# A change to a kernel

A Trainium2 kernel in raw Bass. Each change is traced through the code before it is run; then its result is given, and at the end why.

## The inputs

From the reference program:

~~~python
D_MODEL = 1024
BATCH = 1
SEQ = 1024
DEPTH = 2
DEC_BATCH = 8
DEC_SEQ = 8
PAST_LEN = 2048
PAGE_SIZE = 128
N_A = DEPTH // 2
N_B = DEPTH - N_A
D_RNN = D_MODEL
N_LRU_BLOCKS = 4
LRU_BW = D_RNN // N_LRU_BLOCKS
CONV_W = 4
C_GATE = 8.0
N_HEADS = 16
N_KV_HEADS = 4
HEAD_DIM = 64
GROUP = N_HEADS // N_KV_HEADS
WINDOW = 128
ATTN_BLOCK = WINDOW
N_BUCKETS = 32
MAX_DISTANCE = 128
D_FF = 3 * D_MODEL
FFN_CONV_W = 3
EPS = 1e-6
NEG_INF = -1e30
kernel_name = "yoco_rglru_swa_sink_convffn_step"
~~~

The reference program's inputs, by name, type and shape:

~~~text
x_prompt: float32 [1, 1024, 1024]
x_sample: float32 [8, 8, 1024]
state_lru_h: float32 [1, 8, 1024]
state_lru_conv: float32 [1, 8, 3, 1024]
state_ffn_conv: float32 [2, 8, 2, 3072]
cache_k_win: float32 [8, 128, 4, 64]
cache_v_win: float32 [8, 128, 4, 64]
a_norm: float32 [1, 1024]
a_w_in: float32 [1, 1024, 2048]
a_conv_w: float32 [1, 4, 1024]
a_conv_b: float32 [1, 1024]
a_gate_r_w: float32 [1, 4, 256, 256]
a_gate_r_b: float32 [1, 1024]
a_gate_i_w: float32 [1, 4, 256, 256]
a_gate_i_b: float32 [1, 1024]
a_lambda: float32 [1, 1024]
a_w_out: float32 [1, 1024, 1024]
kv_norm: float32 [1024]
w_kv: float32 [1024, 512]
b_kv: float32 [512]
k_norm: float32 [64]
b_norm: float32 [1, 1024]
w_q: float32 [1, 1024, 1024]
b_q: float32 [1, 1024]
q_norm: float32 [1, 64]
sinks: float32 [1, 16]
w_o: float32 [1, 1024, 1024]
b_o: float32 [1, 1024]
rel_bias: float32 [32, 16]
f_norm: float32 [2, 1024]
f_w_up: float32 [2, 1024, 6144]
f_conv_w: float32 [2, 3, 3072]
f_conv_b: float32 [2, 3072]
f_w_down: float32 [2, 3072, 1024]
~~~

## The kernel

This version passes the check below. Parts that the changes do not touch are left out, as marked.

~~~python
from contextlib import ExitStack
import numpy as np
import concourse.bass as bass
from concourse import mybir
P = 128
F32 = mybir.dt.float32
F32R = mybir.dt.float32r
ACT = mybir.ActivationFunctionType
ALU = mybir.AluOpType
AX_X = mybir.AxisListType.X
ds = bass.ds
D = 1024
SEQ = 1024
DEC_B = 8
DEC_T = 8
NS = DEC_B * DEC_T
T = SEQ + NS
KD = D // P
# ... lines 19 to 21 left out
FT = D_FF // P
FFN_W = 3
HEADS = 16
KV_HEADS = 4
HD = 64
WIN = 128
# ... lines 28 to 35 left out
FB = 6
# ... lines 37 to 46 left out
HT = T // 2
# ... lines 48 to 53 left out
KB = WIN + 1
# ... lines 55 to 60 left out
NFROW = 40
F_W, F_B, F_S = 0, 3, 4
class Tally:
    def __init__(self, eng, sem):
        self.eng, self.sem, self.at = eng, sem, 0
    def mark(self, ins):
        ins.then_inc(self.sem, 1)
        self.at = self.at + 1
    def settle(self):
        self.eng.wait_ge(self.sem, self.at)
# ... lines 71 to 73 left out
def build(nc, A):
    with ExitStack() as ctx:
        def sem(name):
            return ctx.enter_context(nc.semaphore(name))
        base = (nc.sbuf_base + 63) // 64 * 64
        top = [base]
        def at(name, shape, dt, offset):
            return nc.alloc_sbuf_tensor_at(name, shape, dt, offset=offset)
# ... lines 82 to 94 left out
        reg_w = top[0]
# ... lines 96 to 98 left out
        convin = take("convin", [P, 1120], F32)
# ... lines 100 to 107 left out
        fcol = take("fcol", [P, FT, NFROW], F32)
# ... lines 109 to 141 left out
        bias = at("bias", [P, HEADS, 2 * WIN], F32, reg_x)
# ... lines 143 to 162 left out
        rawu = [at("rawu0", [P, 2, 2, 4, P], F32, reg_w), at("rawu1", [P, 2, 2, 4, P], F32, reg_x + 4 * row)]
        slot_a = at("slot_a", [P, 2, 4, P], F32R, reg_w + 2 * KD * P * 4)
        slot_c = at("slot_c", [P, 2, 4, P], F32R, reg_w + 3 * KD * P * 4)
        slot_b = at("slot_b", [P, 2, 4, P], F32R, reg_w + 4 * KD * P * 4)
        wsum = at("wsum", [P, 2, 4, P], F32, reg_w + 5 * KD * P * 4)
# ... lines 168 to 170 left out
        def combo_tile(name, layer, offset):
            return at(f"{name}_{layer}", [P, 2, 4, HT], F32R, offset)
        combos = [{"B11": combo_tile("b11", v, early[v]), "T1": combo_tile("t1c", v, early[v] + 4 * row),
                   "B21": combo_tile("b21", v, early[v] + 8 * row), "B22": combo_tile("b22", v, late[v]),
# ... lines 175 to 181 stand in the diff
        def arena(name, layer, shape, dt, region, first):
            return at(f"{name}_{layer}", shape, dt, region[layer] + first * row)
        ring = [[arena(f"ring{r}", v, [P, 2, 3, HT], F32R, early, 3 * r) for r in range(4)] for v in range(2)]
# ... lines 185 to 189 left out
        part_sums = [t1, t2, sum_rest, convin]
# ... lines 191 to 232 left out
        hist_ready = sem("hist_ready")
        conv_done = sem("conv_done")
        stash_done = sem("stash_done")
        gelu_done = sem("gelu_done")
# ... lines 237 to 241 left out
        unit_raw = [sem(f"unit_raw{s}") for s in range(2)]
# ... lines 243 to 247 left out
        c11_out = sem("c11_out")
        u2_made = sem("u2_made")
        c12_made = sem("c12_made")
        c12_scaled = sem("c12_scaled")
        u3_made = sem("u3_made")
        c21_made = sem("c21_made")
        c22_made = sem("c22_made")
        ye_made = sem("ye_made")
# ... lines 256 to 261 stand in the diff
        h_lo = sem("h_lo")
        xc_hi = sem("xc_hi")
        xc_lo = sem("xc_lo")
# ... lines 265 to 334 left out
        def sp_view(buf, hist):
            w = SEQ + hist
            return buf[:, 0:w], buf[:, w:w + DEC_B * (DEC_T + hist)].rearrange("p (b t) -> p b t", b=DEC_B)
# ... lines 338 to 346 left out
        def root_scratch(m, last=False):
# ... lines 348 to 350 left out
        def requests(ap):
            return ap.rearrange("p (b t) -> p b t", b=DEC_B)
# ... lines 353 to 372 left out
        NP = len(PRODUCTS)
# ... lines 374 to 379 left out
        SB = NFB - 1
        DOWN = ("B11", "B21", "T1", "B22", "T2", "T3", "T4")
        NQ = 4 * NP
# ... lines 383 to 385 left out
        NCM = 4 * (KD // 2) + 4 * SB
# ... lines 387 to 389 left out
        def unit_no(layer, u):
            return FT * layer + u
# ... lines 392 to 401 left out
        def steps_done(layer, b, j, p):
            return ups_done(layer) + NQ * b + 4 * j + p + 1
        def down_combo_at(layer, b, name):
            return NC_ * layer + NCU + NP * b + DOWN.index(name) + 1
        def down_made_at(layer, b, name):
            return NCM * layer + 4 * (KD // 2) + 4 * b + ("T1", "T3", "T2", "T4").index(name) + 1
        def down_sum_at(layer, b, kind, p):
# ... lines 409 to 415 stand in the diff
            if copied_out(b, j):
                return p_copied, NCOPY * layer + 2 * FT + (4 if j == 5 else 0) + p + 1
# ... lines 418 to 431 stand in the diff
            half = slice(HT, T) if name in ("B22", "T2", "T3") else slice(0, HT)
            if name == "B11" and b == 0:
                return first_rows[:, :, half]
            return (part1 if name in ("B11", "T1", "T3") else part2)[layer][:, :, half]
        def pair_group(p):
            return group(PAIR_GROUP[p])
        def pair_sum(p, part):
            return part_sums[p][:, part * HT:(part + 1) * HT]
# ... lines 440 to 459 left out
        P1S, P5S, U2S, U3S = t1[:, 0:HT], t1[:, HT:T], t2[:, 0:HT], t2[:, HT:T]
        C12S = y[:, 0:HT]
        def hidden_row(par):
            return x[:, 6 + par, :]
        def weight_source(par, first, j):
# ... lines 465 to 467 left out
                return rawu[par][:, 1, 1, :, :]
            if j == 1 and first:
# ... lines 470 to 476 stand in the diff
            if tt >= FB * SB:
                return last_rows[layer][:, tt - FB * SB, :]
# ... lines 479 to 626 left out
        def _(eng):
# ... lines 628 to 726 left out
            def unit_load(layer, u):
# ... lines 728 to 731 left out
                elif u == 1:
                    eng.wait_ge(c_lo, combo_at(layer, "T4", "all"))
# ... lines 734 to 736 left out
                for s in range(2):
                    src = w_cols(A["f_w_up"][layer], s * D_FF + u * P).rearrange("p (i e) n -> p i e n", e=2)
                    for e in range(2):
                        eng.dma_start(rawu[par][:, s, e, :, :], src[:, :, e, :]).then_inc(unit_raw[par], 16)
            def ffn(layer, n0):
                down = A["f_w_down"][layer].rearrange("(k p) n -> p k n", p=P)
# ... lines 743 to 752 left out
                def stage(tt):
                    b, second = tt // FB, tt % FB >= 3
                    eng.wait_ge(h_stored, 16 * (FT * layer + tt + 1))
                    if tt >= 3:
                        eng.wait_ge(stage_in[tt % 3], staged(layer, tt - 3))
                    if tt < 3:
                        eng.wait_ge(c_lo, combo_at(layer, "T4", 3))
                    elif b == 0:
                        eng.wait_ge(prod, products_of(layer, gl) + 4)
                    elif b < SB:
                        eng.wait_ge(c_lo, down_combo_at(layer, b - 1, "T4" if second else "T3"))
                    else:
                        eng.wait_ge(prod, steps_done(layer, SB - 1, 4 if second else 3, 3))
                    eng.dma_start(stage_row(layer, tt), h_dram[:, tt, :]).then_inc(stage_in[tt % 3], 16)
                def pair_load(b, p):
                    if b > 0:
                        eng.wait_ge(w_lo, steps_done(layer, b - 1, 6, p))
                        eng.wait_ge(s_made, down_sum_at(layer, b - 1, "S3", p))
                    else:
                        eng.wait_ge(w_lo, products_of(layer, gl) if p < 2 else ups_done(layer))
# ... lines 773 to 784 stand in the diff
                        eng.wait_ge(c_made, down_made_at(layer, 0, "T3"))
                    elif k == 3:
                        eng.wait_ge(prod, ups_done(layer))
# ... lines 788 to 794 left out
                for u in range(FT):
# ... lines 796 to 799 left out
                    if u + 2 < FT:
                        unit_load(layer, u + 2)
                    if u == FT - 4:
# ... lines 803 to 812 stand in the diff
                back(7)
                for b in range(SB):
                    for tt in range(FB * (b + 1), FB * (b + 2)):
                        stage(tt)
# ... lines 817 to 938 left out
        def _(pe):
# ... lines 940 to 1282 left out
            def place_free(u):
# ... lines 1284 to 1287 left out
                kind, i, c = turns[m - 2]
# ... lines 1289 to 1356 left out
            def scores(p):
# ... lines 1358 to 1366 left out
                if b < NB:
                    k0, key = (0, (b - 1) * KB + 2) if b > 0 else (WIN - 1, 0)
# ... lines 1369 to 1411 left out
            def values(p):
# ... lines 1413 to 1418 left out
                if b < NB:
                    for h in range(0 if b > 0 else 1, 2):
                        for e in range(2):
                            h0, col = HD * e, ds((2 * a + e) * HD, HD)
# ... lines 1423 to 1425 left out
                else:
                    pe.wait_ge(cache_gap, 5)
                    pe.wait_ge(vnew_in, 16 * DEC_B)
                    for r in range(DEC_B):
                        c0 = 32 * r
                        for new in range(2):
                            for e in range(2):
                                h0, col, pt = HD * e, ds((2 * a + e) * HD, HD), pt_buffer(2 * p + e)
# ... lines 1434 to 1512 left out
        def _(act):
# ... lines 1514 to 1518 left out
            def prep(n, s, cols, phase=""):
                act.wait_ge(raw_ready[s], raw_count_at(n, phase))
                wait(act, bank_ready[3 * s + 2], n)
                act.activation(whi[s][:, 0:cols], raw[s][:, 0:cols], ACT.Copy).then_inc(hi_ready[s], 1)
# ... lines 1523 to 1548 left out
            def row_roots(c):
                for tt in range(3 * c, 3 * c + 3):
                    act.wait_ge(sq_done, tt + 1)
                for w, t0, t1_ in ((P, 3 * c, min(3 * c + 3, 8)), (NS, 8, 9))[:2 if c == 2 else 1]:
                    act.activation(in_sums[0:w, t0:t1_], in_sums[0:w, t0:t1_], ACT.Sqrt, scale=1.0 / D,
                                   bias=epst[0:w, 0:1]).then_inc(in_root, 1)
# ... lines 1555 to 1583 left out
            def evac_conv(s, n, hist, convs, stashes, buf=convin):
                gp, gs = sp_view(buf, hist)
# ... lines 1586 to 1595 left out
            def lru_block(c, first=False, last=False):
# ... lines 1597 to 1650 left out
                for m in range(2):
                    kt = 2 * c + m
                    for i, (t, (s, n, col)) in enumerate(zip(gate_tiles(c, m), gate_places(m))):
                        for ch in range(3):
# ... lines 1655 to 1657 left out
                            act.activation(t[:, chunk(ch)], bank(b, ch), ACT.Sigmoid,
                                           bias=pcol[:, ds(kt, 1), col]).then_inc(bank_free[b], 1)
# ... lines 1660 to 1741 left out
            def combo_hi(layer, name, i):
                p = 2 if i == "all" else i
                if name in ("B11", "B21", "B22"):
                    act.wait_ge(scaled, KD * layer + 2 * p + (1 if name == "B11" else 2))
                else:
                    act.wait_ge(c_made, NCM * layer + 4 * p + ("T1", "T3", "T2", "T4").index(name) + 1)
                if name in ("B22", "T2", "T3", "T4"):
                    act.wait_ge(bank_ready[5], (N_F0, N_F1)[layer])
                act.activation(combo_part(layer, name, i, 0), combo_source(name, i), ACT.Copy).then_inc(c_hi, 1)
            def weight_hi(layer, u, j):
                gu, par = unit_no(layer, u), u % 2
                if j in (0, 2, 6):
                    act.wait_ge(unit_raw[par], raw_in(layer, u))
# ... lines 1755 to 1760 left out
                elif u == 0 and j == 6:
                    act.wait_ge(c_lo, combo_at(layer, "T4", "all"))
                else:
                    act.wait_ge(prod, products_of(layer, gu) + (-3, -2, -1, 1, 2, 3, 0)[j])
                act.activation(SLOT[PRODUCTS[j][0]][:, 0, :, :], weight_source(par, u == 0, j), ACT.Copy).then_inc(w_hi, 1)
            def product_copy(layer, u, j):
                gu = unit_no(layer, u)
                act.wait_ge(prod, products_of(layer, gu) + j + 1)
                if u == 0:
                    act.wait_ge(sq_added, sq_base((1, 3)[layer]) + 3 * KD)
                wait(act, (u2_made, c22_made)[j], gu)
                act.activation(halved((P1S, P5S)[j]), group(j), ACT.Copy).then_inc(p_copied, 1)
# ... lines 1773 to 1779 stand in the diff
                else:
                    act.wait_ge(s_made, down_sum_at(layer, b, {2: "S1", 3: "S4", 4: "S2", 5: "S3"}[j], p))
                if (b, j) == (0, 0):
                    act.wait_ge(prod, products_of(layer, unit_no(layer, FT - 1)) + (5 if p < 2 else 6))
                elif (b, j) == (0, 1):
                    act.wait_ge(prod, ups_done(layer))
                else:
                    act.wait_ge(prod, steps_done(layer, b - (j == 0), (j - 1) % NP, p))
                act.activation(down_slot(b, j, p, layer)[:, 0, :, :], down_source(layer, j, p), ACT.Copy).then_inc(w_hi, 1)
            def down_combo_hi(layer, b, name):
                g = NP * b + DOWN.index(name)
                if name in ("B11", "B21", "B22"):
                    for r in range(3):
                        act.wait_ge(stage_in[r], staged(layer, FB * b + (0 if name == "B11" else 3) + r))
                else:
                    act.wait_ge(c_made, down_made_at(layer, b, name))
                if g < 4:
                    act.wait_ge(prod, products_of(layer, unit_no(layer, FT - 1)) + (1, 2, 3, 3)[g])
                else:
                    act.wait_ge(prod, steps_done(layer, (g - 4) // NP, (g - 4) % NP, 3))
                act.activation(down_combo(layer, b, name)[:, 0, :, :], down_combo_source(layer, b, name), ACT.Copy)\
                   .then_inc(c_hi, 1)
            def sum_copy(layer, j, p):
# ... lines 1803 to 1807 left out
                elif p == 3:
                    act.wait_ge(conv_done, 2 * (KD + done))
                    act.wait_ge(stash_done, KD + done)
                act.activation(halved(down_target(p, j)), pair_group(p), ACT.Copy).then_inc(p_copied, 1)
            def hidden_hi(layer, t):
                act.wait_ge(stage_in[t % 3], staged(layer, FB * SB + t))
                act.wait_ge(c_lo, down_combo_at(layer, SB - 1, "T4"))
                act.activation(hidden_big(layer)[:, t, :], last_rows[layer][:, t, :], ACT.Copy).then_inc(h_hi, 1)
            def entry(layer, n_first, phase):
# ... lines 1817 to 1819 left out
                def scale(k):
# ... lines 1821 to 1859 left out
                combo_hi(layer, "B22", 3)
                combo_hi(layer, "T2", "all")
                combo_hi(layer, "T2", 3)
# ... lines 1863 to 1865 left out
                combo_hi(layer, "T3", "all")
                combo_hi(layer, "T3", 3)
                weight_hi(layer, 0, 5)
                combo_hi(layer, "T4", "all")
                combo_hi(layer, "T4", 3)
# ... lines 1871 to 1876 stand in the diff
                act.wait_ge(fst_tr, STATE0[layer] + m + 1)
                act.activation(dst, view, ACT.Copy).then_inc(fst_cp, 1)
            def states_to_dram(layer):
# ... lines 1880 to 1888 left out
            def end_copy(m):
                act.wait_ge(tr_ready, NSET + m + 1)
                view, dst = end_out(m)
                act.activation(dst, view, ACT.Copy).then_inc(tr_act, 1)
            def ffn(layer, n0, phase):
                for u in range(1, FT):
# ... lines 1895 to 1900 left out
                    if last:
                        down_combo_hi(layer, 0, "B11")
                    product_copy(layer, u, 1)
                    weight_hi(layer, u, 4)
                    weight_hi(layer, u, 5)
# ... lines 1906 to 1940 stand in the diff
                else:
                    for i in range(KD // 2):
                        for s in range(2):
                            for c in range(3):
                                for kind, job in way_out(i, s, c):
                                    if kind == "f":
# ... lines 1947 to 1951 left out
                            if i < KD // 2 - 1:
                                prep(n0 + i + 1, s, FB * P, phase)
            ffn(0, N_F0, "")
            act.wait_ge(stash_done, KD + FT)
            def token_root(i):
                act.wait_ge(hmean, means_at(i) + 1)
                act.activation(hst[:, i % 2, :], head_sums(i), ACT.Sqrt, bias=epst[:, 0:1]).then_inc(hroot, 1)
# ... lines 1959 to 1962 left out
            def prep_out(m):
# ... lines 1964 to 1969 left out
                act.activation(dst, view, ACT.Copy).then_inc(prep_cp, 1)
# ... lines 1971 to 2115 left out
        def _(dve):
# ... lines 2117 to 2128 left out
            def prep(n, s, cols):
                dve.wait_ge(hi_ready[s], n + 1)
                dve.tensor_tensor(wlo[s][:, 0:cols], raw[s][:, 0:cols], whi[s][:, 0:cols].bitcast(F32), ALU.subtract)\
                   .then_inc(lo_ready[s], 1)
# ... lines 2133 to 2216 left out
            def conv(taps, hist, w, b, hists, free_banks, n, before, buf=convin, y=y, between=None):
                gp, gs = sp_view(buf, hist)
                before()
                for bk in free_banks:
                    dve.wait_ge(bank_free[bk], n + 1)
                dve.wait_ge(hist_ready, hists)
                yp, ys = y[:, 0:SEQ], requests(y[:, SEQ:T])
                for i in range(taps):
                    t = taps - 1 - i
                    for o, g, m in ((yp, gp[:, t:t + SEQ], "p"), (ys, gs[:, :, t:t + DEC_T], "s")):
                        if i == 0:
                            ins = dve.tensor_scalar(o, g, w(t), b, ALU.mult, ALU.add)
                        else:
                            ins = dve.scalar_tensor_tensor(o, g, w(t), o, ALU.mult, ALU.add)
                        if i < taps - 1:
                            seq.mark(ins)
                        else:
                            ins.then_inc(conv_done, 1)
                    if i == 0 and between:
                        between()
                    if i < taps - 1:
                        seq.settle()
            def lru_block(c, start, first=False, last=False):
# ... lines 2240 to 2262 left out
                def gated(m):
                    dve.wait_ge(bank_free[5 if both else 2], 4 * c + 3 + m)
                    tb = gate_tiles(c, m)[1]
                    ins = dve.tensor_tensor(tb, tb, block_input(m), ALU.mult)
# ... lines 2267 to 2353 left out
            def added(n, i, s, c, bias_col):
# ... lines 2355 to 2357 left out
                if bias_col is None:
                    ins = dve.tensor_tensor(xt, bank(b, c), xt, ALU.add)
                else:
                    ins = dve.scalar_tensor_tensor(xt, bank(b, c), pcol[:, ds(2 * i + s, 1), bias_col], xt,
# ... lines 2362 to 2399 left out
            def combo_lo(layer, name, i):
                dve.wait_ge(c_hi, combo_at(layer, name, i))
                dve.tensor_tensor(combo_part(layer, name, i, 1), combo_source(name, i), combo_part(layer, name, i, 0).bitcast(F32),
                                  ALU.subtract).then_inc(c_lo, 1)
# ... lines 2404 to 2409 left out
            def take_c11(layer, u):
                gu = unit_no(layer, u)
                dve.wait_ge(prod, products_of(layer, gu) + 3)
                dve.wait_ge(conv_done, 2 * (KD + gu))
                dve.wait_ge(stash_done, KD + gu)
                dve.tensor_tensor(halved(convin[:, FFN_W - 1:FFN_W - 1 + HT]), group(0), halved(rstd[:, 0:HT]), ALU.mult)\
                   .then_inc(c11_out, 1)
            def make_u2(layer, u):
# ... lines 2418 to 2420 left out
                dve.tensor_tensor(halved(U2S), group(2), halved(P1S), ALU.add).then_inc(u2_made, 1)
            def make_c12(layer, u):
# ... lines 2423 to 2425 left out
                dve.tensor_tensor(halved(C12S), group(1), halved(U2S), ALU.add).then_inc(c12_made, 1)
            def make_u3(layer, u):
                gu = unit_no(layer, u)
# ... lines 2429 to 2431 left out
                dve.tensor_tensor(halved(U3S), group(3), halved(U2S), ALU.add).then_inc(u3_made, 1)
            def make_c21(layer, u):
                gu = unit_no(layer, u)
                dve.wait_ge(prod, products_of(layer, gu) + 7)
                dve.wait_ge(u3_made, gu + 1)
# ... lines 2437 to 2449 stand in the diff
            def make_hidden(layer, u):
                gu, row_ = unit_no(layer, u), hidden_row(u % 2)
# ... lines 2452 to 2454 left out
                dve.tensor_tensor(row_, row_, y[:, :], ALU.mult).then_inc(h_made, 1)
            def down_weight_lo(layer, b, j, p):
                dve.wait_ge(w_hi, steps_done(layer, b, j, p))
                slot = down_slot(b, j, p, layer)
                dve.tensor_tensor(slot[:, 1, :, :], down_source(layer, j, p), slot[:, 0, :, :].bitcast(F32), ALU.subtract)\
                   .then_inc(w_lo, 1)
            def down_combo_lo(layer, b, name):
                dve.wait_ge(c_hi, down_combo_at(layer, b, name))
                tile = down_combo(layer, b, name)
                dve.tensor_tensor(tile[:, 1, :, :], down_combo_source(layer, b, name), tile[:, 0, :, :].bitcast(F32), ALU.subtract)\
                   .then_inc(c_lo, 1)
            def down_combo_make(layer, b, name):
                k2, t1_ = part2[layer], part1[layer][:, :, 0:HT]
                if name == "T2":
                    dve.wait_ge(c_lo, down_combo_at(layer, b, "B22"))
                    dve.wait_ge(c_made, down_made_at(layer, b, "T3"))
                    ins = dve.tensor_tensor(k2[:, :, HT:T], k2[:, :, HT:T], t1_, ALU.subtract)
                else:
                    dve.wait_ge(c_lo, down_combo_at(layer, b, "B21"))
                    dve.wait_ge(c_made, down_made_at(layer, b, "T2"))
                    ins = dve.tensor_tensor(k2[:, :, 0:HT], k2[:, :, HT:T], k2[:, :, 0:HT], ALU.subtract)
                ins.then_inc(c_made, 1)
            def down_take(layer, b, j, p):
# ... lines 2478 to 2489 left out
                if j == 6:
                    ins = dve.scalar_tensor_tensor(out, pair_group(p), -1.0, out, ALU.mult, ALU.add)
                else:
                    ins = dve.tensor_tensor(out, pair_group(p), out, ALU.add)
# ... lines 2494 to 2558 left out
            def ffn(layer, n0):
                for u in range(1, FT):
# ... lines 2561 to 2577 left out
                    make_c12(layer, u)
                    make_u3(layer, u)
                    if last:
# ... lines 2581 to 2590 stand in the diff
                    if q > 0 and not copied_out((q - 1) // NQ, (q - 1) % NQ // 4):
                        down_take(layer, (q - 1) // NQ, (q - 1) % NQ // 4, (q - 1) % 4)
                    if 0 < q < SB * NQ - 2:
                        down_weight_lo(layer, (q + 2) // NQ, (q + 2) % NQ // 4, (q + 2) % 4)
                    if q == 3:
# ... lines 2596 to 2625 stand in the diff
                                    if kind == "y" and job % 2 == 1:
                                        end_copy(job)
                            if i < KD // 2 - 1:
# ... lines 2629 to 2634 stand in the diff
            dve.memset(strip_in_sb[BUCKETS:BUCKETS + 1, FV:FV + HEADS], 1.0).then_inc(strip_one, 1)
            def kv_out(m, s, c):
                b = 3 * s + c
                dve.wait_ge(bank_ready[b], N_KV + m + 1)
                if m == 1:
                    dve.tensor_tensor((t1, t2)[s][:, chunk(c)], bank(b, c), rstd[:, chunk(c)], ALU.mult)\
# ... lines 2641 to 2643 left out
                if c == 2:
                    dve.tensor_tensor(kf[:, s, KS:KT], ps[:, b, 2 * WIN:2 * WIN + NS], rstd[:, SEQ:T], ALU.mult)
# ... lines 2646 to 2659 left out
            def spread_norm(i, c):
                dve.wait_ge(hspread, spreads_at(i) + c + 1)
                root = spread_out(i, c)
                if i >= 2:
                    q = qz[:, i - 2, chunk(c)]
                    dve.scalar_tensor_tensor(q, q, qkn[:, 0:1], root, ALU.mult, ALU.mult).then_inc(hnorm, 1)
# ... lines 2666 to 2671 left out
                dve.scalar_tensor_tensor(keys, keys, qkn[:, 1:2], root[:, 0:nb * WIN].rearrange("p (b q) -> p b q", b=nb),
                                         ALU.mult, ALU.mult).then_inc(hnorm, 1)
# ... lines 2674 to 2714 left out
            def before_exp(i):
# ... lines 2716 to 2732 left out
                if b < NB:
                    k0 = 0 if b > 0 else WIN - 1
# ... lines 2735 to 2825 left out
        def _(pool):
# ... lines 2827 to 2831 left out
            def add(v, k, c):
                pool.wait_ge(sq_done, sq_base(v) + 3 * k + c + 1)
                pool.wait_ge(sq_added, sq_base(v) + 3 * k + c - 2)
                pool.tensor_tensor(t2[:, chunk(c)], t2[:, chunk(c)], t1[:, chunk(c)], ALU.add).then_inc(sq_added, 1)
            def norm_lo(u, c, m):
                for k in range(1, KD, 2):
                    pool.wait_ge(xn_mult, 24 * u + 8 * c + k + 1)
                    pool.wait_ge(xn_hi, 24 * u + 8 * c + k + 1)
                    pool.tensor_tensor(m[1][k][:, chunk(c)], norm_buffer(u, 8 * c + k),
                                       m[0][k][:, chunk(c)].bitcast(F32), ALU.subtract).then_inc(xn_lo_pool, 1)
# ... lines 2842 to 2851 stand in the diff
                for c in range(3):
                    add(v, KD - 1, c)
                if v == 2:
                    bias_table()
# ... lines 2856 to 2861 left out
            def history(hist, src, convs, stashes, buf=convin):
                gp, gs = sp_view(buf, hist)
                wait(pool, conv_done, convs)
# ... lines 2865 to 2868 left out
                ins.then_inc(hist_ready, 1)
            def new_state(hist, dst_p, dst_s, b, n, buf):
                gp, gs = sp_view(buf, hist)
# ... lines 2872 to 2949 left out
            def weight_sum(layer, u, m):
                gu, par = unit_no(layer, u), u % 2
                a11, a12 = rawu[par][:, 0, 0, :, :], rawu[par][:, 0, 1, :, :]
                a21, a22 = rawu[par][:, 1, 0, :, :], rawu[par][:, 1, 1, :, :]
                s1 = wsum0[:, :, :] if u == 0 else wsum[:, 0, :, :]
                if m == 0:
                    pool.wait_ge(unit_raw[par], raw_in(layer, u))
                    if u > 0:
                        pool.wait_ge(w_lo, weights_at(layer, gu - 1, 5))
                    ins = pool.tensor_tensor(s1, a21, a22, ALU.add)
                elif m == 1:
# ... lines 2961 to 2963 left out
                    ins = pool.tensor_tensor(wsum[:, 1, :, :], s1, a11, ALU.subtract)
                elif m == 2:
                    pool.wait_ge(s_made, sums_of(layer, gu) + 2)
                    pool.wait_ge(w_lo, weights_at(layer, gu, 1))
                    ins = pool.tensor_tensor(wsum[:, 0, :, :], a12, wsum[:, 1, :, :], ALU.subtract)
                else:
                    pool.wait_ge(w_lo, weights_at(layer, gu, 3))
                    ins = pool.tensor_tensor(wsum[:, 0, :, :], a11, a21, ALU.subtract)
                ins.then_inc(s_made, 1)
            def combo(layer, i, m):
                k0, done = 2 * i, NCM * layer + 4 * i
                if m == 0:
                    pool.wait_ge(c_lo, combo_at(layer, "B11", i))
                    ins = pool.tensor_tensor(x_half(k0, 0), x_half(k0, 1), x_half(k0, 0), ALU.subtract)
                elif m == 1:
                    pool.wait_ge(scaled, KD * layer + k0 + 2)
                    pool.wait_ge(c_made, done + 1)
                    ins = pool.tensor_tensor(x_half(k0, 1), x_half(k0 + 1, 1), x_half(k0, 1), ALU.subtract)
                elif m == 2:
                    pool.wait_ge(c_lo, combo_at(layer, "T1", i))
                    ins = pool.tensor_tensor(x_half(k0, 0), x_half(k0 + 1, 1), x_half(k0, 0), ALU.subtract)
                else:
                    pool.wait_ge(c_lo, combo_at(layer, "B21", i))
                    pool.wait_ge(c_made, done + 3)
# ... lines 2988 to 2995 stand in the diff
                    if b > 0:
                        pool.wait_ge(w_lo, steps_done(layer, b - 1, 4, p))
                    else:
                        pool.wait_ge(prod, products_of(layer, unit_no(layer, FT - 1)) + 6)
                    ins = pool.tensor_tensor(total, a21, a22, ALU.add)
                elif kind == "S2":
                    pool.wait_ge(s_made, down_sum_at(layer, b, "S1", p))
                    pool.wait_ge(w_lo, steps_done(layer, b, 2, p))
                    ins = pool.tensor_tensor(total, total, a11, ALU.subtract)
                elif kind == "S4":
                    pool.wait_ge(s_made, down_sum_at(layer, b, "S2", p))
                    pool.wait_ge(w_lo, steps_done(layer, b, 1, p))
                    ins = pool.tensor_tensor(a12, a12, total, ALU.subtract)
                else:
                    pool.wait_ge(s_made, down_sum_at(layer, b, "S2", p))
                    pool.wait_ge(w_lo, steps_done(layer, b, 0, p))
                    ins = pool.tensor_tensor(a11, a11, a21, ALU.subtract)
                ins.then_inc(s_made, 1)
            def down_combo_make(layer, b, name):
                p1, p2 = part1[layer], part2[layer]
                k1 = first_rows[:, :, :] if b == 0 else p1
                if name == "T1":
# ... lines 3018 to 3029 stand in the diff
                if kind == "x12":
                    event, count = taken_at(layer, SB - 1, 4, p)
                    pool.wait_ge(event, count)
                    ins = pool.tensor_tensor(x_half(2 * p, 1), x_half(2 * p, 1), y2, ALU.add)
                elif kind == "y3":
                    event, count = taken_at(layer, SB - 1, 5, p)
                    pool.wait_ge(event, count)
                    ins = pool.tensor_tensor(y3, y3, y2, ALU.add)
                elif kind == "x22":
                    pool.wait_ge(finished, finished_at(layer, "y3", p))
                    ins = pool.tensor_tensor(x_half(2 * p + 1, 1), x_half(2 * p + 1, 1), y3, ALU.add)
                else:
                    pool.wait_ge(finished, finished_at(layer, "y3", p))
                    event, count = taken_at(layer, SB - 1, 6, p)
                    pool.wait_ge(event, count)
                    ins = pool.tensor_tensor(x_half(2 * p + 1, 0), x_half(2 * p + 1, 0), y3, ALU.add)
                ins.then_inc(finished, 1)
# ... lines 3047 to 3049 left out
            def unit_state(layer, u):
                gp, gs = sp_view(convin, 2)
                pool.wait_ge(conv_done, 2 * (KD + unit_no(layer, u)) + 2)
                pool.tensor_copy(fstash[:, u:u + 1, 0:2], gp[:, SEQ:SEQ + 2].rearrange("p (o w) -> p o w", o=1))
                pool.tensor_copy(fstash[:, u:u + 1, 2:18].rearrange("p o (b w) -> p (o b) w", b=DEC_B),
                                 gs[:, :, DEC_T:]).then_inc(stash_done, 1)
            def scale_c12(layer, u):
                gu = unit_no(layer, u)
                gp, gs = sp_view(convin, 2)
                pool.wait_ge(c12_made, gu + 1)
                pool.wait_ge(conv_done, 2 * (KD + gu))
                pool.tensor_tensor(gp[:, 2 + HT:2 + SEQ], C12S[:, 0:SEQ - HT], rstd[:, HT:SEQ], ALU.mult)
                pool.tensor_tensor(gs[:, :, 2:], requests(C12S[:, SEQ - HT:HT]), requests(rstd[:, SEQ:T]), ALU.mult)\
                    .then_inc(c12_scaled, 1)
            def make_c22(layer, u):
                gu = unit_no(layer, u)
                pool.wait_ge(u3_made, gu + 1)
                if u < 2:
                    pool.wait_ge(c_lo, combo_at(layer, "T4", 3))
# ... lines 3069 to 3102 left out
            def ffn(layer):
# ... lines 3104 to 3114 left out
                down_combo_make(layer, 0, "T1")
                down_combo_make(layer, 0, "T3")
                unit_state(layer, FT - 1)
                for b in range(SB):
# ... lines 3119 to 3122 left out
                        down_sum_make(layer, b, "S4", p)
                    for p in range(4):
                        down_sum_make(layer, b, "S3", p)
# ... lines 3126 to 3146 stand in the diff
            pool.memset(vp[:, :, :], 0.0).then_inc(vp_zero, 1)
            for i in range(NSTEP):
                if NB <= i < NB + 4:
# ... lines 3150 to 3159 left out
                pool.tensor_tensor(w, w, inv.broadcast_to([P, m, w.shape[2]]), ALU.mult).then_inc(p_ready, 1)
# ... lines 3161 to 3183 left out
def kernel(**inputs):
# ... lines 3185 to 3190 left out
    for name, a in [*inputs.items(), ("onehot", onehot_strip())]:
        a = _np.ascontiguousarray(a)
        arrays[f"in_{name}"] = a
        A[name] = nc.dram_tensor(f"in_{name}", a.shape, _mybir.dt.from_np(a.dtype), kind="ExternalInput").ap()
    for name, shape in _OUTS:
        A[name] = nc.dram_tensor(f"out_{name}", shape, _mybir.dt.float32, kind="ExternalOutput").ap()
# ... lines 3197 to 3199 left out
~~~

## The check

Each version is built for the chip and then run in the instruction-level simulator with its race detector on. The run must end, and the outputs must be finite and agree with the reference within bounds. A version can fail by a data race, a semaphore race, a deadlock, NaN or inf, wrong values, a read of memory that it has not written, or a refusal by the build. The simulator fills memory that was never written with NaN and refuses most reads of bytes that still belong to an earlier tile.

## Change 1, to the kernel above

~~~diff
--- before.py
+++ after.py
@@ -175,7 +175,7 @@
                    "T2": combo_tile("t2c", v, late[v] + 4 * row), "T3": combo_tile("t3c", v, late[v] + 8 * row),
                    "T4": combo_tile("t4c", v, reg_c)} for v in range(2)]
         first_rows = at("first_rows", [P, 3, T], F32, reg_x)
-        down_raw = [at(f"down_raw{p}", [P, 2, 2, 3, P], F32, reg_w + p * 12 * P * 4) for p in range(4)]
+        down_raw = [at(f"down_raw{p}", [P, 2, 3, 2, P], F32, reg_w + p * 12 * P * 4) for p in range(4)]
         later_slots = at("later_slots", [P, 4, 2, 3, P], F32R, reg_c)
         sum_rest = at("sum_rest", [P, T], F32, reg_c + 4 * 6 * P * 4)
         assert 4 * 6 * P + T <= 4 * T
@@ -256,6 +256,7 @@
         h_made = sem("h_made")
         h_stored = sem("h_stored")
         down_out = sem("down_out")
+        tap_made = sem("tap_made")
         finished = sem("finished")
         stage_in = [sem(f"stage_in{r}") for r in range(3)]
         h_hi = sem("h_hi")
@@ -409,7 +410,7 @@
             order = {"S1": p, "S2": 4 + 2 * p, "S4": 5 + 2 * p, "S3": 12 + p}
             return NSL * layer + 4 * FT + 16 * b + order[kind] + 1
         def down_raw_in(layer, b, p):
-            return 64 * ((FT // 2 + 2 * SB) * layer + FT // 2 + 2 * b + p // 2 + 1)
+            return 64 * (FT // 2) * (layer + 1) + 32 * (2 * SB * layer + 2 * b + p // 2 + 1)
         def copied_out(b, j):
             return b == 0 and j in (0, 5)
         def taken_at(layer, b, j, p):
@@ -418,14 +419,19 @@
             moved = [4 * (NP * c + i) + r for c in range(SB) for i in range(NP) for r in range(4) if not copied_out(c, i)]
             return down_out, len(moved) * layer + moved.index(4 * (NP * b + j) + p) + 1
         def finished_at(layer, kind, p):
-            order = {"x12": p, "y3": 4 + 2 * p, "x22": 5 + 2 * p, "x21": 12 + p}
-            return 16 * layer + order[kind] + 1
+            if p < 2:
+                order = {"x12": p, "y3": 2 + 2 * p, "x22": 3 + 2 * p, "x21": 6 + p}[kind]
+            else:
+                order = 4 * p + ("x12", "y3", "x22", "x21").index(kind)
+            return 16 * layer + order + 1
         def down_slot(b, j, p, layer):
             return (first_slots[layer] if (b, j) == (0, 0) else later_slots)[:, p, :, :, :]
+        def down_block(p, out, part):
+            return down_raw[p][:, part, :, out, :]
         def down_source(layer, j, p):
             if j in (2, 4):
                 return down_sum[layer][:, p, :, :]
-            return down_raw[p][:, 1 if j == 6 else 0, 0 if j in (0, 5) else 1, :, :]
+            return down_block(p, 1 if j == 6 else 0, 0 if j in (0, 5) else 1)
         def down_combo(layer, b, name):
             return ring[layer][(NP * b + DOWN.index(name)) % 4]
         def down_combo_source(layer, b, name):
@@ -470,7 +476,7 @@
                 return wsum0[:, :, :]
             return wsum[:, 1 if j == 4 else 0, :, :]
         def raw_in(layer, u):
-            return 64 * ((FT // 2 + 2 * SB) * layer + u // 2 + 1)
+            return 64 * (FT // 2 * layer + u // 2 + 1) + 32 * 2 * SB * layer
         def stage_row(layer, tt):
             if tt < 3:
                 return first_rows[:, tt, :]
@@ -773,12 +779,14 @@
                         eng.wait_ge(s_made, sums_of(layer, gl) if p < 2 else sums_of(layer, gl + 1))
                         if p > 0:
                             eng.wait_ge(prod, products_of(layer, gl) + (0, 4, 6, 5)[p])
-                    eng.wait_ge(unit_raw[p % 2], down_raw_in(layer, b, p) - 64)
-                    for s in range(2):
-                        for e in range(2):
-                            k0, col = FB * b + 3 * e, (2 * p + s) * P
-                            eng.dma_start(down_raw[p][:, s, e, :, :], down[:, k0:k0 + 3, col:col + P])\
-                               .then_inc(unit_raw[p % 2], 16)
+                    if b > 0 or p > 1:
+                        eng.wait_ge(unit_raw[p % 2], down_raw_in(layer, b, p) - 32)
+                    else:
+                        eng.wait_ge(unit_raw[p], raw_in(layer, FT - 2 + p))
+                    for e in range(2):
+                        k0 = FB * b + 3 * e
+                        eng.dma_start(down_raw[p][:, e, :, :, :].rearrange("p k s n -> p k (s n)"),
+                                      down[:, k0:k0 + 3, 2 * p * P:2 * (p + 1) * P]).then_inc(unit_raw[p % 2], 16)
                 def back(k):
                     if k < 3:
                         eng.wait_ge(c_lo, down_combo_at(layer, 0, "B11"))
@@ -803,10 +811,11 @@
                         for tt in range(3):
                             stage(tt)
                 pair_load(0, 1)
-                for tt in range(3, FB):
-                    stage(tt)
+                stage(3)
                 pair_load(0, 3)
                 pair_load(0, 2)
+                stage(4)
+                stage(5)
                 for k in (4, 6, 5, 3, 0, 2, 1):
                     back(k)
                 store(FT - 1)
@@ -1773,7 +1782,15 @@
             def gelu(layer, u):
                 gu = unit_no(layer, u)
                 act.wait_ge(conv_done, 2 * (KD + gu) + 2)
-                act.activation(y[:, :], y[:, :], ACT.Gelu_apprx_tanh).then_inc(gelu_done, 1)
+                bias_at = 20 * layer + F_B
+                act.activation(y[:, :], y[:, :], ACT.Gelu_apprx_tanh, bias=fcol[:, u, bias_at:bias_at + 1]).then_inc(gelu_done, 1)
+            def newest_tap(layer, u):
+                gu, tap = unit_no(layer, u), 20 * layer + F_W + FFN_W - 1
+                gp, gs = sp_view(convin, 2)
+                act.wait_ge(c11_out, gu + 1)
+                act.wait_ge(c12_scaled, gu + 1)
+                for out, g in ((y[:, 0:SEQ], gp[:, 2:2 + SEQ]), (requests(y[:, SEQ:T]), gs[:, :, 2:])):
+                    act.activation(out, g, ACT.Copy, scale=fcol[:, u, tap:tap + 1]).then_inc(tap_made, 1)
             def down_weight_hi(layer, b, j, p):
                 if j in (0, 1, 6):
                     act.wait_ge(unit_raw[p % 2], down_raw_in(layer, b, p))
@@ -1871,6 +1888,7 @@
                 weight_hi(layer, 0, 6)
                 weight_hi(layer, 1, 0)
                 weight_hi(layer, 1, 1)
+                newest_tap(layer, 0)
             entry(0, N_OUT, "")
             def state_copy(layer, m):
                 _, view, dst = state_jobs(layer)[m]
@@ -1906,35 +1924,41 @@
                     if last:
                         down_weight_hi(layer, 0, 0, 0)
                         down_weight_hi(layer, 0, 0, 1)
+                        newest_tap(layer, u)
+                        down_weight_hi(layer, 0, 0, 2)
                         down_combo_hi(layer, 0, "B21")
                     else:
                         weight_hi(layer, u + 1, 0)
                         weight_hi(layer, u + 1, 1)
+                        newest_tap(layer, u)
                 for q in range(SB * NQ):
                     b, j, p = q // NQ, q % NQ // 4, q % 4
                     if q > 0:
                         b1, j1, p1 = (q - 1) // NQ, (q - 1) % NQ // 4, (q - 1) % 4
                         if copied_out(b1, j1):
                             sum_copy(layer, j1, p1)
-                    if q + 2 < SB * NQ:
+                    if 0 < q < SB * NQ - 2:
                         down_weight_hi(layer, (q + 2) // NQ, (q + 2) % NQ // 4, (q + 2) % 4)
                     if q == 1:
                         gelu(layer, FT - 1)
-                    name_at = {4: "T1", 6: "B22", 11: "T2", 12: "T3", 14: "T4"}
-                    if q < 16:
-                        if q in name_at:
-                            down_combo_hi(layer, 0, name_at[q])
+                    name_at = {4: "T1", 6: "B22", 11: "T2", 12: "T3", 16: "T4"}
+                    if q in name_at:
+                        down_combo_hi(layer, 0, name_at[q])
+                    elif q == 18:
+                        down_combo_hi(layer, 1, "B11")
+                    elif q < 20:
+                        pass
                     elif q % 4 == 0 and q // 4 + 3 < SB * NP:
                         g = q // 4 + 3
                         down_combo_hi(layer, g // NP, DOWN[g % NP])
-                    elif q >= SB * NQ - 8:
-                        t = q - (SB * NQ - 8)
+                    elif q >= SB * NQ - 9:
+                        t = q - (SB * NQ - 9)
                         if t < FB:
                             hidden_hi(layer, t)
-                        else:
-                            prep(n0, t - FB, FB * P, phase)
+                        elif t > FB:
+                            prep(n0, t - FB - 1, FB * P, phase)
                 if layer == 0:
-                    act.wait_ge(finished, 16)
+                    act.wait_ge(finished, 8)
                     with act.Fori(0, KD // 2 - 1) as i:
                         residual(n0 + i, i, 2, C_KVN, sb, FB * P, phase)
                     last_residual(n0 + KD // 2 - 1, 2, C_KVN, split_b, KD * P, "")
@@ -2437,13 +2461,20 @@
                 wait(dve, h_stored, 16 * (gu - 1))
                 dve.scalar_tensor_tensor(halved(hidden_row(u % 2)[:, 0:HT]), group(2), -1.0, halved(U3S), ALU.mult, ALU.add)\
                    .then_inc(c21_made, 1)
-            def unit_conv(layer, u, between=None):
-                gu, col = unit_no(layer, u), 20 * layer
-                def inputs():
-                    dve.wait_ge(c11_out, gu + 1)
-                    dve.wait_ge(c12_scaled, gu + 1)
-                conv(FFN_W, 2, lambda t: fcol[:, u, col + F_W + t:col + F_W + t + 1], fcol[:, u, col + F_B:col + F_B + 1],
-                     KD + gu + 1, (), 0, inputs, between=between)
+            def unit_conv(layer, u):
+                gu, col = unit_no(layer, u), 20 * layer + F_W
+                gp, gs = sp_view(convin, 2)
+                dve.wait_ge(tap_made, 2 * (gu + 1))
+                dve.wait_ge(hist_ready, KD + gu + 1)
+                for t in (1, 0):
+                    for out, g in ((y[:, 0:SEQ], gp[:, t:t + SEQ]), (requests(y[:, SEQ:T]), gs[:, :, t:t + DEC_T])):
+                        ins = dve.scalar_tensor_tensor(out, g, fcol[:, u, col + t:col + t + 1], out, ALU.mult, ALU.add)
+                        if t == 1:
+                            seq.mark(ins)
+                        else:
+                            ins.then_inc(conv_done, 1)
+                    if t == 1:
+                        seq.settle()
             def scale_gelu(layer, u):
                 dve.wait_ge(gelu_done, unit_no(layer, u) + 1)
                 dve.tensor_tensor(y[:, :], y[:, :], rstd[:, :], ALU.mult).then_inc(ye_made, 1)
@@ -2581,10 +2612,9 @@
                         down_weight_lo(layer, 0, 0, 1)
                     else:
                         weight_lo(layer, u + 1, 1)
-                    def meanwhile():
                         make_c21(layer, FT - 1)
                         down_weight_lo(layer, 0, 0, 2)
-                    unit_conv(layer, u, meanwhile if last else None)
+                    unit_conv(layer, u)
                 down_combo_lo(layer, 0, "B21")
                 for q in range(SB * NQ):
                     b = q // NQ
@@ -2596,30 +2626,32 @@
                         scale_gelu(layer, FT - 1)
                     elif q == 4:
                         make_hidden(layer, FT - 1)
-                    if q < 16:
-                        if q in (5, 7, 12, 13, 15):
-                            down_combo_lo(layer, 0, {5: "T1", 7: "B22", 12: "T2", 13: "T3", 15: "T4"}[q])
-                        if q in (9, 13):
+                    if q < 20:
+                        if q in (5, 7, 12, 13, 17, 19):
+                            name, to = {5: ("T1", 0), 7: ("B22", 0), 12: ("T2", 0), 13: ("T3", 0), 17: ("T4", 0),
+                                        19: ("B11", 1)}[q]
+                            down_combo_lo(layer, to, name)
+                        if q in (9, 15):
                             down_combo_make(layer, 0, "T2" if q == 9 else "T4")
-                    elif q < SB * NQ - 8:
+                    elif q < SB * NQ - 9:
                         t, g = q % NQ, (q - 1) // 4 + 3
                         if t in (2, 6) and b > 0:
                             down_combo_make(layer, b, "T2" if t == 2 else "T4")
                         if q % 4 == 1 and g < SB * NP:
                             down_combo_lo(layer, g // NP, DOWN[g % NP])
                     else:
-                        t = q - (SB * NQ - 8)
+                        t = q - (SB * NQ - 9)
                         if t < FB:
                             hidden_lo(layer, t)
-                        else:
-                            if t == FB:
+                        elif t > FB:
+                            if t == FB + 1:
                                 dve.wait_ge(w_lo, steps_done(layer, SB - 1, NP - 1, 3))
-                            prep(n0, t - FB, FB * P)
+                            prep(n0, t - FB - 1, FB * P)
                 down_take(layer, SB - 1, NP - 1, 3)
-                dve.wait_ge(finished, 16 * (layer + 1))
                 if layer == 1:
                     for i in range(KD // 2):
                         for s in range(2):
+                            dve.wait_ge(finished, 16 + min(8 + 4 * i, 16))
                             for c in range(3):
                                 added(n0 + i, i, s, c, None)
                                 for kind, job in way_out(i, s, c):
@@ -2629,6 +2661,7 @@
                                 prep(n0 + i + 1, s, FB * P)
                     return
                 with dve.Fori(0, KD // 2 - 1) as i:
+                    dve.wait_ge(finished, 4 * i + 8)
                     residual(n0 + i, i, FB * P, low=(1, C_KVN, sb))
                 last_residual(n0 + KD // 2 - 1, 2, 1, C_KVN, split_b, KD * P)
             ffn(0, N_F0)
@@ -2842,10 +2875,14 @@
             def bias_table():
                 pool.dma_start(strip_in_sb[0:BUCKETS, FV:FV + HEADS], A["rel_bias"]).then_inc(strip_in, 16)
                 pool.dma_start(strip_in_sb[:, 0:FV], A["onehot"]).then_inc(strip_in, 16)
-            def sum_squares(v):
+            def clear_squares():
+                pool.wait_ge(finished, 8)
                 for c in range(3):
                     seq.mark(pool.memset(t2[:, chunk(c)], 0.0))
                 seq.settle()
+            def sum_squares(v, cleared=False):
+                if not cleared:
+                    clear_squares()
                 with pool.Fori(0, KD - 1) as k:
                     for c in range(3):
                         add(v, k, c)
@@ -2988,8 +3025,7 @@
                     ins = pool.tensor_tensor(x_half(k0 + 1, 0), x_half(k0, 0), x_half(k0 + 1, 0), ALU.subtract)
                 ins.then_inc(c_made, 1)
             def down_sum_make(layer, b, kind, p):
-                a11, a12 = down_raw[p][:, 0, 0, :, :], down_raw[p][:, 0, 1, :, :]
-                a21, a22 = down_raw[p][:, 1, 0, :, :], down_raw[p][:, 1, 1, :, :]
+                a11, a12, a21, a22 = [down_block(p, out, part) for out in range(2) for part in range(2)]
                 total = down_sum[layer][:, p, :, :]
                 if kind == "S1":
                     pool.wait_ge(unit_raw[p % 2], down_raw_in(layer, b, p))
@@ -3018,12 +3054,14 @@
                     pool.wait_ge(c_lo, down_combo_at(layer, b, "B11"))
                     if b == 0:
                         pool.wait_ge(prod, products_of(layer, unit_no(layer, FT - 1)) + 5)
-                    ins = pool.tensor_tensor(p1[:, :, 0:HT], k1[:, :, HT:T], k1[:, :, 0:HT], ALU.subtract)
+                    for i in range(3):
+                        ins = pool.tensor_tensor(p1[:, i, 0:HT], k1[:, i, HT:T], k1[:, i, 0:HT], ALU.subtract)
                 else:
                     for r in range(3):
                         pool.wait_ge(stage_in[r], staged(layer, FB * b + 3 + r))
                     pool.wait_ge(c_made, down_made_at(layer, b, "T1"))
-                    ins = pool.tensor_tensor(p1[:, :, HT:T], p2[:, :, HT:T], k1[:, :, HT:T], ALU.subtract)
+                    for i in range(3):
+                        ins = pool.tensor_tensor(p1[:, i, HT:T], p2[:, i, HT:T], k1[:, i, HT:T], ALU.subtract)
                 ins.then_inc(c_made, 1)
             def finish(layer, kind, p):
                 y2, y3 = pair_sum(p, 0), pair_sum(p, 1)
@@ -3126,21 +3164,25 @@
                     if b < SB - 1:
                         down_combo_make(layer, b + 1, "T1")
                         down_combo_make(layer, b + 1, "T3")
-                for p in range(4):
+                for p in range(2):
                     finish(layer, "x12", p)
-                for p in range(4):
+                for p in range(2):
                     finish(layer, "y3", p)
                     finish(layer, "x22", p)
-                for p in range(4):
+                for p in range(2):
                     finish(layer, "x21", p)
+                if layer == 0:
+                    clear_squares()
+                for p in range(2, 4):
+                    for kind in ("x12", "y3", "x22", "x21"):
+                        finish(layer, kind, p)
             pool.wait_ge(z_last, 6)
             pool.wait_ge(hlast_done, KD)
             pool.wait_ge(tr_act, n_set_act)
             pool.wait_ge(tr_dve, n_set_dve)
             entry(0)
             ffn(0)
-            pool.wait_ge(finished, 16)
-            sum_squares(2)
+            sum_squares(2, True)
             for c in range(3):
                 norm_lo(1, c, split_b)
             pool.wait_ge(prep_tr, N_CK)
~~~

### Trace

**Step 1. Inventory, in diff order.**
- `down_raw` shape goes from `[P,2,2,3,P]` to `[P,2,3,2,P]`, with the same bytes.
- New semaphore `tap_made`.
- `down_raw_in` and `raw_in` count 32 per down pair instead of 64.
- `finished_at` has a new order. `down_block` is added and `down_source` reads through it.
- `pair_load` uses two DMAs per pair instead of four, with a new guard for b = 0, p < 2. `stage(4)` and `stage(5)` move after the loads of pairs 3 and 2.
- ScalarE: Gelu takes a bias. `newest_tap` writes `y`. Down weight (0,0,2) is made earlier. The combos, `hidden_hi` and `prep` are rescheduled, and the `finished` wait drops from 16 to 8.
- VectorE: `unit_conv` has two taps and `meanwhile` is removed. The combo and hidden schedule moves, and the `finished` waits are split.
- Pool: `clear_squares` is split out with a wait on `finished`. `down_sum_make` and T1/T3 are rewritten, `finish` is reordered, and `sum_squares(2, True)` is called.

**Step 2. Raw counts.** FT = 24, and `FB = 6` gives four blocks, so SB = 3 if NFB is FT/FB (that line is left out). A unit adds 4·16 = 64 on its parity, and 12 units give 768 per layer. A down pair now adds 2·16 = 32, and 2·3 pairs per parity add 192. Layer 0 therefore ends at 960. `raw_in(1, 0)` = 64·13 + 192 = 1024 = 960 + 64, which agrees. `down_raw_in(0,0,0)` = 768 + 32 = 800. The guard for p = 0 is `raw_in(0,22)` = 64·12 = 768, all units landed. For p = 2 the guard is 832 − 32 = 800. Two loads of one parity are never in flight together, so the counts hold.

**Step 3. Layout of `down_raw`.** The DMA writes `[:, e, :, :, :]` as k, s, n, and merging (s n) is contiguous over 2·128 columns. The source covers columns 2pP to 2(p+1)P. `down_block(p, out, part)` reads `[:, part, :, out, :]`, so out = s and part = e. The old j = 6 source was a21 (s = 1, e = 0); the new call is `down_block(p, 1, 0)`. For j in 0 and 5 the source is a11, and for j in 1 and 3 it is a12. The list comprehension gives (0,0), (0,1), (1,0), (1,1), which is a11, a12, a21, a22. The layout agrees.

**Step 4. `finished_at`.** Pool issues x12(0), x12(1), y3(0), x22(0), y3(1), x22(1), x21(0), x21(1) as counts 1 to 8. The formula gives y3 at 3 + 2p and x22 at 4 + 2p, so 3, 4, 5, 6, and x21 at 7 and 8. For p = 2 it gives 9 to 12 and for p = 3 it gives 13 to 16, in issue order. The counts match. The residual wait `4 * i + 8` gives 8, 12 and 16, which covers pair i.

**Step 5. The new first tap.** Does `newest_tap` overwrite `y` while it is still read? `make_c12` writes `y` on VectorE and `scale_c12` on Pool reads it. ScalarE waits on `c12_scaled >= gu+1`, so the read of `C12S` has ended. `unit_conv` waits `tap_made >= 2*(gu+1)`, and both tap writes increment it. Its t = 1 instructions are marked and settled before t = 0. Two last `conv_done` increments per unit keep `2*(KD+gu)+2`. The bias that used to be in the first tap now enters Gelu before the function, as `func(scale*in+bias)`, so the value is preserved.

**Step 6. VectorE unit loop, after `meanwhile` is removed.** The lines now read:
`else:` / `weight_lo(layer, u + 1, 1)` / `make_c21(layer, FT - 1)` / `down_weight_lo(layer, 0, 0, 2)`, then `unit_conv(layer, u)` one level out. The two kept lines were the body of `def meanwhile():`. Their indentation equals that of `weight_lo`, so with the `def` line gone they belong to the `else` branch. Which values of u take that branch? The `if` arm does `down_weight_lo(layer, 0, 0, 1)`, matching the last-unit arm on ScalarE, so `else` is u = 1 to 22.
- u = 1, layer 0: `make_c21(0, 23)` executes `dve.wait_ge(prod, products_of(layer, gu) + 7)` with gu = 23, then `u3_made >= 24`.
- `u3_made` is incremented only by `make_u3` on VectorE itself, once per unit. After units 0 and 1 it stands at 2. Units 2 to 23 come later in the same stream.

VectorE therefore waits for its own future increments. The stream order alone is enough for this; no timing can release it.
- u = 23: the `if` arm no longer makes c21 or weight (0,0,2). That would be a second fault, never reached.

**Step 7. Pool's `clear_squares`.** It begins with `pool.wait_ge(finished, 8)`, and `sum_squares(v)` calls it whenever `cleared` is false. `finished` is incremented only by `finish` on Pool, inside `ffn`. Is there an uncleared call before `ffn(0)`? Any such call would be in left-out lines. However, `product_copy` for u = 0 of layer 0 waits `sq_added >= sq_base(1) + 3*KD`, and the printed `add(v, k, c)` calls that raise `sq_added` are in `sum_squares`. If v = 1 goes that way, in Pool's stream before `ffn(0)`, Pool waits for eight increments that only its own later `finish` calls make. `finished` is 0 there. That is a second self-wait, earlier in time than Step 6, resting on an unseen call.

**Step 8. Remaining places.** T1 and T3 are split into three row operations with the increment on the last. Each names disjoint rows of the same Pool engine and partitions, and every core keeps its own 16 partitions, so the last completion follows the earlier ones per core. T4 now goes high at q = 16 and low at q = 17, after its make at q = 15. B11 of block 1 goes at 18 and 19. `hidden_hi` starts at q = 84 − 9 = 75, and `prep` covers t = 7 and 8, two calls as before. `clear_squares` in `ffn(0)` waits for 8, after x21(1), before the memset of `t2`, which is pair 1's sum; that placement is sound.

**Step 9. Weighing.** The counts, layout, tap order and `finished` order close. Two self-waits remain. Pool's wait on `finished` before any `finish` would be met first. VectorE's wait at u = 1 for unit 23's products and `u3_made` 24 is certain from the printed lines on every schedule. Both end the same way, with no engine able to advance. The forecast is a deadlock.

Verdict before the run: it deadlocks (chance of passing: 2 in 100).

### Result

The version deadlocked.

~~~text
DeadlockException: Deadlock detected!
simulate(): machine quiescent with 8 timeline(s) still parked — deadlock:
  Core 0: DVE waits for PE, PE waits for DVE.
  The program has branches, so an instruction said to be still to come may never run.
  Core 0: DVE is stuck at I-17727 (EventSemaphore, just before kernel.py:2462): prod (Sem173) is 16 and must be >= 168. PE I-3858 (Matmult, kernel.py:1183) adds 1 on each pass of its loop, and PE is stuck in that loop at I-24329; 237 more instructions would add to it.
  Core 0: PE is stuck at I-24329 (FusedRegOps, just before kernel.py:1181): w_lo (Sem172) is 16 and must be >= 17. DVE I-17730 (TensorTensor, kernel.py:2490) would add 1, but comes 2 instructions after I-17727, where DVE is stuck; 529 more instructions would add to it.
  Core 0: SP is stuck at I-365 (EventSemaphore, just before kernel.py:758): h_made (Sem183) is 1 and must be >= 2. DVE I-17758 (TensorTensor, kernel.py:2486) would add 1, but comes 18 instructions after I-17727, where DVE is stuck; 46 more instructions would add to it.
  Core 0: ACT is stuck at I-13713 (Activation, kernel.py:1786): conv_done (Sem160) is 18 and must be >= 20. DVE I-17736 (TensorScalarPtr, kernel.py:2471) would add 1, but comes 6 instructions after I-17727, where DVE is stuck; 93 more instructions would add to it.
  Core 0: PL is stuck at I-22532 (TensorCopy, kernel.py:3091): conv_done (Sem160) is 18 and must be >= 20. DVE I-17736 (TensorScalarPtr, kernel.py:2471) would add 1, but comes 6 instruc
~~~

## Trying a fix

Step 6 found it: line 2462 is the wait in `make_c21(layer, FT - 1)`, and 168 is 7·23 + 7, while `prod` is 16. PE needs `w_lo` 17 from VectorE. The two lines must run only for the last unit.

~~~diff
--- before.py
+++ after.py
@@ -2613,4 +2613,5 @@
                     else:
                         weight_lo(layer, u + 1, 1)
+                    if last:
                         make_c21(layer, FT - 1)
                         down_weight_lo(layer, 0, 0, 2)
~~~

Units 1 to 22 now go straight to `unit_conv`, and unit 23 makes c21 and weight (0,0,2) once, matching ScalarE's order. `newest_tap` needs neither, so waiting before the convolution closes no cycle. Pool stands in unit 1 of `ffn(0)`, past the point where Step 7 expected a wait on `finished`. The risk is a fault in the later down schedule or the `finished` waits, never reached so far; the printed counts agree. Chance of passing: 84 in 100.

The patched version passed the check.

The run confirms that confining both calls to the last unit ends the deadlock, and that the reworked down schedule and `finished` waits pass the check; the patched version was not run on a chip. It cures the fault without an added wait. In the last unit both calls now precede all of VectorE's taps instead of sitting between two of them. One detail above is loose: the stuck wait stands just before line 2462, and that line itself is the `scalar_tensor_tensor` of `make_c21`.

## Why change 1 failed

A wait cannot be met by work queued behind it on a path that it blocks. The rule comes from the code and the message. Before the change, `meanwhile if last else None` kept both calls to the last unit. A chip would hang too (not run): the Trainium skill's page "Debugging Trainium Hangs" lists unsatisfiable semaphore waits as a cause, and VectorE's queue is strict FIFO.

The trace in hindsight. Step 6 decided it, by placing the two calls in the `else` branch and evaluating their waits at u = 1. The wait that the message names is the first of them, on `prod`, so the reported cycle runs through PE; the wait on `u3_made` behind it was never reached. Its second point, unit 23 losing its c21 and weight, is real in the failing version, was never reached, and is removed by the repair.

Step 9 is false in "Two self-waits remain" and "would be met first": Pool was parked in unit 1 of `ffn(0)`, past that point. Step 7 raised that second self-wait from a call that it supposed in left-out lines. The result settles that no uncleared call blocks Pool before `ffn(0)`. The patched version keeps the same `pool.wait_ge(finished, 8)` and passes, so it is no fault there.

Step 3 is false in "The old j = 6 source was a21 (s = 1, e = 0); the new call is `down_block(p, 1, 0)`". Before and after the change, the last index is `0 if j in (0, 5) else 1`, which is 1 for j = 6. The old source was a22, and the new call is `down_block(p, 1, 1)`, also a22. The layout still agrees.

To carry over. When a nested callback is removed from a loop and its body kept, check which branch the kept lines now belong to, then evaluate their waits at the first trip that takes it.
